# Ordering of the fox attention prologue on VectorE against the query projection, and the score-bank waits in the TensorE page loop

A Trainium2 kernel in raw Bass, reviewed for correctness before it was run.

## The reference

~~~python
import jax, jax.numpy as jnp
from jax import lax
import numpy as np
D_MODEL = 1024
BATCH = 1
SEQ = 256
DEPTH = 2
DEC_BATCH = 8
DEC_SEQ = 8
PAST_LEN = 1024
PAGE_SIZE = 128
N_A = DEPTH // 2
N_B = DEPTH - N_A
GLA_HEADS = 4
GLA_DK = D_MODEL // 2
GLA_DV = D_MODEL
GLA_DKH = GLA_DK // GLA_HEADS
GLA_DVH = GLA_DV // GLA_HEADS
GLA_GATE_RANK = 16
GLA_GATE_TAU = 16.0
GLA_CHUNK = 64
GLA_IN = 2 * GLA_DK + 2 * GLA_DV + GLA_GATE_RANK
FOX_HEADS = 8
FOX_HD = D_MODEL // FOX_HEADS
FOX_DIM = FOX_HEADS * FOX_HD
FOX_BLOCK_Q = 128
FOX_BF_MIN = 2.0
FOX_BF_MAX = 12.0
KV_OUT = 2 * FOX_DIM + FOX_HEADS
N_EXPERTS = 64
TOP_K = 8
N_GROUPS = 8
TOPK_GROUPS = 4
D_EXPERT = 256
D_SHARED = 256
ROUTED_SCALE = 2.5
EXPERT_BLOCK = 128
DEEPNORM_ALPHA = (2 * DEPTH) ** 0.25
DEEPNORM_BETA = (8 * DEPTH) ** -0.25
LN_EPS = 1e-5
RMS_EPS = 1e-6
kernel_name = 'yoco_gla_fox_moe_decoder_step'
def _layer_norm(x, g, b):
    xf = x.astype(jnp.float32)
    xc = xf - jnp.mean(xf, -1, keepdims=True)
    var = jnp.mean(xc * xc, -1, keepdims=True)
    return (xc * lax.rsqrt(var + LN_EPS) * g.astype(jnp.float32) + b.astype(jnp.float32)).astype(x.dtype)
def _gla_chunked(q, k, v, log_a, s0):
    B, T, H, dk = q.shape
    dv = v.shape[-1]
    c = min(GLA_CHUNK, T)
    n = -(-T // c)
    pad = n * c - T
    def blocks(a):
        a = jnp.pad(a, ((0, 0), (0, pad), (0, 0), (0, 0)))
        return a.reshape(B, n, c, H, a.shape[-1]).transpose(1, 0, 3, 2, 4)
    qb, kb, vb, ab = blocks(q), blocks(k), blocks(v), blocks(log_a)
    bcum = jnp.cumsum(ab, axis=3)
    causal = jnp.tril(jnp.ones((c, c), dtype=bool))
    def step(S, inp):
        qc, kc, vc, bc = inp
        b_last = bc[:, :, -1:, :]
        q_dec = qc * jnp.exp(bc)
        k_dec = kc * jnp.exp(-bc)
        inter = jnp.einsum('bhcd,bhde->bhce', q_dec, S)
        att = jnp.where(causal, jnp.einsum('bhcd,bhsd->bhcs', q_dec, k_dec), 0.0)
        intra = jnp.einsum('bhcs,bhse->bhce', att, vc)
        S_new = S * jnp.exp(b_last[:, :, 0, :, None]) + jnp.einsum('bhsd,bhse->bhde', kc * jnp.exp(b_last - bc), vc)
        return S_new, inter + intra
    S_T, o = lax.scan(step, s0, (qb, kb, vb, bcum))
    o = o.transpose(1, 0, 3, 2, 4).reshape(B, n * c, H, dv)[:, :T]
    return o, S_T
def _gla_mixer(u, s0, w_in, w_a2, b_a, norm_g, w_o):
    B, T, _ = u.shape
    p = u @ w_in
    q, k, v, g, a_lr = jnp.split(p, [GLA_DK, 2 * GLA_DK, 2 * GLA_DK + GLA_DV, 2 * GLA_DK + 2 * GLA_DV], axis=-1)
    log_a = jax.nn.log_sigmoid((a_lr @ w_a2 + b_a).astype(jnp.float32)) / GLA_GATE_TAU
    qh = q.astype(jnp.float32).reshape(B, T, GLA_HEADS, GLA_DKH) * (GLA_DKH ** -0.5)
    kh = k.astype(jnp.float32).reshape(B, T, GLA_HEADS, GLA_DKH)
    vh = v.astype(jnp.float32).reshape(B, T, GLA_HEADS, GLA_DVH)
    o, s_T = _gla_chunked(qh, kh, vh, log_a.reshape(B, T, GLA_HEADS, GLA_DKH), s0.astype(jnp.float32))
    o = o * lax.rsqrt(jnp.mean(o * o, -1, keepdims=True) + RMS_EPS) * norm_g.astype(jnp.float32)
    o = o.reshape(B, T, GLA_DV) * jax.nn.silu(g.astype(jnp.float32))
    return o.astype(u.dtype) @ w_o, s_T
def _shared_kv(x, silu_c, kv_w_mod, kv_b_mod, kv_w, fox_b_f):
    B, T, _ = x.shape
    m = (silu_c @ kv_w_mod + kv_b_mod)[:, None, :]
    sh, sc = jnp.split(m, 2, axis=-1)
    p = (x * (1 + sc) + sh) @ kv_w
    k = p[..., :FOX_DIM].reshape(B, T, FOX_HEADS, FOX_HD)
    v = p[..., FOX_DIM:2 * FOX_DIM].reshape(B, T, FOX_HEADS, FOX_HD)
    logf = jax.nn.log_sigmoid(p[..., 2 * FOX_DIM:].astype(jnp.float32) + fox_b_f.astype(jnp.float32))
    return k, v, logf
def _fox_context(k_new, v_new, logf_new, past):
    f_new = jnp.cumsum(logf_new, axis=1)
    if past is None:
        return k_new, v_new, f_new, f_new, 0
    k_past, v_past, logf_past = past
    lf = logf_past.astype(jnp.float32)
    suffix = lax.cumsum(lf, axis=1, reverse=True) - lf
    k_all = jnp.concatenate([k_past.astype(k_new.dtype), k_new], axis=1)
    v_all = jnp.concatenate([v_past.astype(v_new.dtype), v_new], axis=1)
    return k_all, v_all, f_new, jnp.concatenate([-suffix, f_new], axis=1), k_past.shape[1]
def _forgetting_attention(q, k, v, fq, fk, q_off):
    Tq, hd = q.shape[1], q.shape[3]
    scale = hd ** -0.5
    outs = []
    for a in range(0, Tq, FOX_BLOCK_Q):
        b = min(a + FOX_BLOCK_Q, Tq)
        nk = q_off + b
        s = jnp.einsum('bqhd,bkhd->bhqk', q[:, a:b], k[:, :nk], preferred_element_type=jnp.float32) * scale
        s = s + jnp.swapaxes(fq[:, a:b], 1, 2)[..., None] - jnp.swapaxes(fk[:, :nk], 1, 2)[:, :, None, :]
        mask = jnp.arange(nk)[None, :] <= (q_off + jnp.arange(a, b))[:, None]
        p = jax.nn.softmax(jnp.where(mask, s, -jnp.inf), axis=-1)
        outs.append(jnp.einsum('bhqk,bkhd->bqhd', p.astype(v.dtype), v[:, :nk], preferred_element_type=jnp.float32))
    return jnp.concatenate(outs, axis=1)
def _fox_mixer(u, ctx, w_q, w_o):
    k, v, fq, fk, q_off = ctx
    B, T, _ = u.shape
    q = (u @ w_q).reshape(B, T, FOX_HEADS, FOX_HD)
    o = _forgetting_attention(q, k, v, fq, fk, q_off)
    return o.reshape(B, T, FOX_DIM).astype(u.dtype) @ w_o
def _swiglu(x, wg, wu, wd):
    return (jax.nn.silu(x @ wg) * (x @ wu)) @ wd
def _route(xf, w_router, router_bias):
    N = xf.shape[0]
    s = jax.nn.sigmoid((xf @ w_router).astype(jnp.float32))
    sb = s + router_bias.astype(jnp.float32)
    g_score = lax.top_k(sb.reshape(N, N_GROUPS, N_EXPERTS // N_GROUPS), 2)[0].sum(-1)
    _, g_idx = lax.top_k(g_score, TOPK_GROUPS)
    g_mask = (g_idx[..., None] == jnp.arange(N_GROUPS)).any(axis=1)
    e_mask = jnp.repeat(g_mask, N_EXPERTS // N_GROUPS, axis=1)
    _, idx = lax.top_k(jnp.where(e_mask, sb, -jnp.inf), TOP_K)
    w = jnp.take_along_axis(s, idx, axis=-1)
    w = w / jnp.sum(w, -1, keepdims=True) * ROUTED_SCALE
    return idx, w
def _routed_experts(xf, idx, w, w_gate, w_up, w_down):
    N, D = xf.shape
    M = N * TOP_K
    flat_e = idx.reshape(-1)
    order = jnp.argsort(flat_e)
    se = flat_e[order]
    counts = jnp.bincount(flat_e, length=N_EXPERTS)
    padded = (counts + EXPERT_BLOCK - 1) // EXPERT_BLOCK * EXPERT_BLOCK
    pad_end = jnp.cumsum(padded)
    pad_start = pad_end - padded
    grp_start = jnp.cumsum(counts) - counts
    dest = pad_start[se] + jnp.arange(M) - grp_start[se]
    n_blocks = -(-M // EXPERT_BLOCK) + N_EXPERTS
    R = n_blocks * EXPERT_BLOCK
    row_tok = jnp.zeros((R,), jnp.int32).at[dest].set((order // TOP_K).astype(jnp.int32))
    row_w = jnp.zeros((R,), jnp.float32).at[dest].set(w.reshape(-1)[order])
    block_e = jnp.minimum(jnp.searchsorted(pad_end, jnp.arange(n_blocks) * EXPERT_BLOCK, side='right'), N_EXPERTS - 1)
    def block_fn(args):
        toks, e = args
        xb = xf[toks]
        return _swiglu(xb, w_gate[e], w_up[e], w_down[e])
    yb = lax.map(block_fn, (row_tok.reshape(n_blocks, EXPERT_BLOCK), block_e))
    return jax.ops.segment_sum(yb.reshape(R, D) * row_w[:, None], row_tok, num_segments=N)
def _moe(u, router_w, router_bias, w_gate, w_up, w_down, sh_gate, sh_up, sh_down):
    B, T, D = u.shape
    xf = u.reshape(B * T, D)
    idx, w = _route(xf, router_w, router_bias)
    routed = _routed_experts(xf, idx, w, w_gate, w_up, w_down)
    return (routed.astype(u.dtype) + _swiglu(xf, sh_gate, sh_up, sh_down)).reshape(B, T, D)
def _trunk(x, c, gla_s0, past, W):
    silu_c = jax.nn.silu(c.astype(jnp.float32)).astype(x.dtype)
    new_gla = []
    ctx = None
    for l in range(DEPTH):
        mod = (silu_c @ W['ada_w'][l] + W['ada_b'][l])[:, None, :]
        sh_a, sc_a, g_a, sh_m, sc_m, g_m = jnp.split(mod, 6, axis=-1)
        u = x * (1 + sc_a) + sh_a
        if l < N_A:
            out, s_T = _gla_mixer(u, gla_s0[l], W['gla_w_in'][l], W['gla_w_a2'][l], W['gla_b_a'][l],
                                  W['gla_norm_g'][l], W['gla_w_o'][l])
            new_gla.append(s_T)
        else:
            out = _fox_mixer(u, ctx, W['fox_w_q'][l - N_A], W['fox_w_o'][l - N_A])
        x = _layer_norm(DEEPNORM_ALPHA * x + (1 + g_a) * out, W['ln_g'][l, 0], W['ln_b'][l, 0])
        u = x * (1 + sc_m) + sh_m
        y = _moe(u, W['router_w'][l], W['router_bias'][l], W['exp_w_gate'][l], W['exp_w_up'][l],
                 W['exp_w_down'][l], W['sh_w_gate'][l], W['sh_w_up'][l], W['sh_w_down'][l])
        x = _layer_norm(DEEPNORM_ALPHA * x + (1 + g_m) * y, W['ln_g'][l, 1], W['ln_b'][l, 1])
        if l == N_A - 1:
            k_new, v_new, logf_new = _shared_kv(x, silu_c, W['kv_w_mod'], W['kv_b_mod'], W['kv_w'], W['fox_b_f'])
            ctx = _fox_context(k_new, v_new, logf_new, past)
    return x, jnp.stack(new_gla), k_new, v_new, logf_new
def setup_inputs(seed: int = 0) -> dict:
    key = jax.random.key(seed)
    ks = jax.random.split(key, 32)
    f32 = jnp.float32
    def nrm(i, shape, scale=1.0):
        return jax.random.normal(ks[i], shape, f32) * scale
    n_pages = PAST_LEN // PAGE_SIZE
    n_used = DEC_BATCH * n_pages
    n_phys = n_used + max(n_used // 4, 1)
    d = D_MODEL
    head_bias = jnp.linspace(FOX_BF_MIN, FOX_BF_MAX, FOX_HEADS, dtype=f32)
    return {
        'x_prompt': nrm(0, (BATCH, SEQ, d)),
        'x_sample': nrm(1, (DEC_BATCH, DEC_SEQ, d)),
        'c_prompt': nrm(2, (BATCH, d)),
        'c_sample': nrm(3, (DEC_BATCH, d)),
        'state_gla': nrm(4, (N_A, DEC_BATCH, GLA_HEADS, GLA_DKH, GLA_DVH), 0.5),
        'cache_k': nrm(5, (n_phys, PAGE_SIZE, FOX_HEADS, FOX_HD)),
        'cache_v': nrm(6, (n_phys, PAGE_SIZE, FOX_HEADS, FOX_HD)),
        'cache_logf': jax.nn.log_sigmoid(head_bias + nrm(7, (n_phys, PAGE_SIZE, FOX_HEADS), 0.5)),
        'page_table': jax.random.permutation(ks[8], n_phys)[:n_used].reshape(DEC_BATCH, n_pages).astype(jnp.int32),
        'gla_w_in': nrm(9, (N_A, d, GLA_IN), d ** -0.5),
        'gla_w_a2': nrm(10, (N_A, GLA_GATE_RANK, GLA_DK), GLA_GATE_RANK ** -0.5),
        'gla_b_a': nrm(11, (N_A, GLA_DK), 0.1),
        'gla_norm_g': 1.0 + nrm(12, (N_A, GLA_DVH), 0.02),
        'gla_w_o': nrm(13, (N_A, GLA_DV, d), GLA_DV ** -0.5 * DEEPNORM_BETA),
        'kv_w_mod': nrm(14, (d, 2 * d), 0.1 * d ** -0.5),
        'kv_b_mod': nrm(15, (2 * d,), 0.01),
        'kv_w': nrm(16, (d, KV_OUT), d ** -0.5),
        'fox_b_f': head_bias + nrm(17, (FOX_HEADS,), 0.1),
        'fox_w_q': nrm(18, (N_B, d, FOX_DIM), d ** -0.5),
        'fox_w_o': nrm(19, (N_B, FOX_DIM, d), FOX_DIM ** -0.5 * DEEPNORM_BETA),
        'ada_w': nrm(20, (DEPTH, d, 6 * d), 0.1 * d ** -0.5),
        'ada_b': nrm(21, (DEPTH, 6 * d), 0.01),
        'ln_g': 1.0 + nrm(22, (DEPTH, 2, d), 0.02),
        'ln_b': nrm(23, (DEPTH, 2, d), 0.01),
        'router_w': nrm(24, (DEPTH, d, N_EXPERTS), d ** -0.5),
        'router_bias': nrm(25, (DEPTH, N_EXPERTS), 0.01),
        'exp_w_gate': nrm(26, (DEPTH, N_EXPERTS, d, D_EXPERT), d ** -0.5),
        'exp_w_up': nrm(27, (DEPTH, N_EXPERTS, d, D_EXPERT), d ** -0.5),
        'exp_w_down': nrm(28, (DEPTH, N_EXPERTS, D_EXPERT, d), D_EXPERT ** -0.5 * DEEPNORM_BETA),
        'sh_w_gate': nrm(29, (DEPTH, d, D_SHARED), d ** -0.5),
        'sh_w_up': nrm(30, (DEPTH, d, D_SHARED), d ** -0.5),
        'sh_w_down': nrm(31, (DEPTH, D_SHARED, d), D_SHARED ** -0.5 * DEEPNORM_BETA),
    }
def reference(x_prompt, x_sample, c_prompt, c_sample, state_gla, cache_k, cache_v, cache_logf, page_table,
              gla_w_in, gla_w_a2, gla_b_a, gla_norm_g, gla_w_o, kv_w_mod, kv_b_mod, kv_w, fox_b_f,
              fox_w_q, fox_w_o, ada_w, ada_b, ln_g, ln_b, router_w, router_bias,
              exp_w_gate, exp_w_up, exp_w_down, sh_w_gate, sh_w_up, sh_w_down):
    W = dict(gla_w_in=gla_w_in, gla_w_a2=gla_w_a2, gla_b_a=gla_b_a, gla_norm_g=gla_norm_g, gla_w_o=gla_w_o,
             kv_w_mod=kv_w_mod, kv_b_mod=kv_b_mod, kv_w=kv_w, fox_b_f=fox_b_f, fox_w_q=fox_w_q, fox_w_o=fox_w_o,
             ada_w=ada_w, ada_b=ada_b, ln_g=ln_g, ln_b=ln_b, router_w=router_w, router_bias=router_bias,
             exp_w_gate=exp_w_gate, exp_w_up=exp_w_up, exp_w_down=exp_w_down,
             sh_w_gate=sh_w_gate, sh_w_up=sh_w_up, sh_w_down=sh_w_down)
    s0_prompt = jnp.zeros((N_A, x_prompt.shape[0], GLA_HEADS, GLA_DKH, GLA_DVH), jnp.float32)
    y_prompt, gla_prompt, k_prompt, v_prompt, logf_prompt = _trunk(x_prompt, c_prompt, s0_prompt, None, W)
    db, n_pages = page_table.shape
    past_len = n_pages * PAGE_SIZE
    past = (cache_k[page_table].reshape(db, past_len, FOX_HEADS, FOX_HD),
            cache_v[page_table].reshape(db, past_len, FOX_HEADS, FOX_HD),
            cache_logf[page_table].reshape(db, past_len, FOX_HEADS))
    y_sample, gla_sample, k_sample, v_sample, logf_sample = _trunk(x_sample, c_sample, state_gla, past, W)
    return (y_prompt, y_sample, gla_prompt, gla_sample, k_prompt, v_prompt, logf_prompt, k_sample, v_sample, logf_sample)
_drawn_inputs = setup_inputs
def setup_inputs(seed=0):
    import zlib
    import numpy as np
    out = dict(_drawn_inputs(seed))
    spreads = {}
    factors = {'kv_b_mod': 3.894}
    for name, (base, spread) in spreads.items():
        noise = np.random.default_rng([zlib.crc32(name.encode()), seed]).standard_normal(out[name].shape)
        drawn = base * np.exp(spread * noise) if base else spread * noise
        out[name] = __import__('jax').numpy.asarray(drawn.astype(out[name].dtype))
    for name, factor in factors.items():
        out[name] = (out[name] * factor).astype(out[name].dtype)
    return out
~~~

## The kernel before

This version failed with a data race:

~~~text
RaceCondition: Single-core race (core 0)
READ(work) without proper synchronization with prior op WRITE(work) which is Activation instruction #360, but this READ is only synchronized with Activation instructions through #347.
Prior Instruction I-2657 : ACT Activation wait:S[lin_full2]>=18 out=[dt.float32@work_set+2560:[[12200, 128], [1, 320]]] in=[dt.float32@bank5_set:[[512, 128], [1, 320]], 0, 0.08838834764831845, 0] func=ActivationFunctionType.Copy  update:S[lin_free2]++1
Current Instruction I-5342 : DVE TensorCopy wait:S[fqc_loaded]>=128 out=[dt.float32@work_set+10368:[[12200, 128], [32, 4], [1, 8]]] in=[dt.float32@work_set+2816:[[12200, 128], [320, 4], [1, 8]]]  update:S[dve_step]++1
~~~

Parts that the change does not touch are left out, as marked.

~~~python
from contextlib import ExitStack
import concourse.bass as bass
import numpy as np
from concourse import mybir
F32 = mybir.dt.float32
I32 = mybir.dt.int32
ALU = mybir.AluOpType
ACT = mybir.ActivationFunctionType
AX = mybir.AxisListType.X
ds = bass.ds
P = 128
D = 1024
KT = D // P
SEQ, DB, DT = 256, 8, 8
TOK = SEQ + DB * DT
COMB_DVE = 384
SHARED_FROM = 7
SHARED_TO = SHARED_FROM + 9
TILES = [(0, 128), (128, 128), (256, 64)]
ST = 2
GH, GK, GV, RANK, CHUNK = 4, 128, 256, 16, 64
GD = GH * GK
TAU = 16.0
FH, HD = 8, 128
PAGES, PAGE = 8, 128
PAST = PAGES * PAGE
CTX = PAST + DT
NE, TOPK, NG, TOPG, FE = 64, 8, 8, 4, 256
CAP = 64
BLOCKS = TOK // CAP
OVER = (TOK * TOPK) // (CAP + 1)
OVER_PEELED = 2
OVER_GROUPS = OVER // 8 + 1
OVER_LIST = 8 * (OVER_GROUPS + 1)
ALPHA = 4.0 ** 0.25
LN_EPS, RMS_EPS = 1e-5, 1e-6
ROUTED = 2.5
NOBODY = 1 << 13
NEG = -1e30
ADA_N = 28
W_IN_N = 3072
FIRST_ADA = 4
ADA_DIRECT = 4
GLA_FIRST = 4
ADA_AFTER = [2] * GLA_FIRST
ADA_IN_TILE = 5
ADA_IN_SAMPLE = ADA_N - FIRST_ADA - sum(ADA_AFTER) - 2 * ADA_IN_TILE
UNIT = 2048
UNITS = 9
MOD_CHUNK = {("shift_a", 0): 0, ("scale_a", 0): 2, ("gate_a", 0): 4, ("shift_m", 0): 6, ("scale_m", 0): 8,
# ... lines 51 to 113 left out
SMALL_LOADS = 6
Y_STORED = [[(l + 1) * len(range(s, NE, 3)) for s in range(3)] for l in range(2)]
KV_SLOTS = [((j, t), 3 * j + t if j < 2 else (6 + j - 2 if t == 2 else None)) for j in range(4) for t in range(3)]
GROUPS = 2 * DB
INPUTS = ["x_prompt", "x_sample", "c_prompt", "c_sample", "state_gla", "cache_k", "cache_v", "cache_logf",
# ... lines 119 to 121 left out
COLUMN_CHUNKS = {"ada_w": 512, "kv_w_mod": 512, "gla_w_in": 512, "gla_w_o": 512, "kv_w": 512, "fox_w_q": 512,
# ... lines 123 to 143 left out
OUTPUTS = [("y_prompt", (1, SEQ, D)), ("y_sample", (DB, DT, D)), ("gla_prompt", (1, 1, GH, GK, GV)),
# ... lines 145 to 147 left out
def hybrid_trunk_step(nc, W, O):
    ctx = ExitStack()
    sems = {}
    def sem(name):
        if name not in sems:
            sems[name] = ctx.enter_context(nc.semaphore(name))
        return sems[name]
    def sb(name, shape, dt=F32):
        return ctx.enter_context(nc.sbuf_tensor(name, shape, dt))
    def scratch(name, shape, dt=F32):
        return nc.dram_tensor(name, shape, dt)
    def dram(ap, offset, dims):
        return bass.AP(tensor=ap.tensor, offset=offset, ap=dims)
    with ctx:
# ... lines 162 to 210 left out
        psum = [ctx.enter_context(nc.psum_tensor(f"bank{i}", [P, 512], F32)) for i in range(8)]
# ... lines 212 to 333 left out
        for g in range(GROUPS):
            fox_pe += ["ps_full"] + ["ogT_full"] * (g >= 2) + ["pt_full"] * (3 * (g >= 1)) + ["p_turned", "po_full"]
            fox_act += ["exp_ready"] * (g >= 1) + ["p_exp_ready"] + ["pt_act"] * (2 * (g >= 1))
            fox_act += ["p_T_ready", "o_prompt_done"]
            fox_dve += ["p_max_ready"] + ["og_done"] * (g >= 2) + ["pt_dve"] * (g >= 1) + ["p_norm_ready", "sc_half"]
            fox_dve += ["og_ready"] * (g >= 1) + ["kn_ready"] * (g + 1 < GROUPS) + ["max_ready"]
        fox_pe += ["ogT_full"] + ["pt_full"] * 3 + ["ogT_full"]
# ... lines 341 to 375 left out
        plan_jobs += [("comb", 0, t) for t in range(3)]
        plan_jobs += [("kv", j, t) for j in range(4) for t in range(3)] + [("w_q", h) for h in range(FH)]
        plan_jobs += [("fox_wo", j, t) for t in range(3) for j in range(2)]
        plan_jobs += [("comb", 1, t) for t in range(3)]
# ... lines 380 to 399 left out
        def plan():
# ... lines 401 to 430 left out
            for j in range(2):
                wr.take(("w_q", j), 2, last_use(lin, ("w_q", 4 * j + 3)))
            wr.at(0)
            for half in range(2):
# ... lines 435 to 451 left out
        NSUB = 4
# ... lines 453 to 498 left out
        def _(sp):
# ... lines 500 to 588 left out
            for j in range(2):
                load_linear(("w_q", j), W["fox_w_q"], j)
            sp.wait_ge(sem("small_loaded"), 16 * SMALL_LOADS)
            load_pages(0, True)
# ... lines 593 to 598 left out
        def _(pool):
# ... lines 600 to 777 left out
            with pool.Fori(1, DB) as b:
                for s in range(2):
                    pool.wait_ge(sem("sc_ready"), b * 2 + (s - 1))
                    fetch_bias(b, s)
                    pool.wait_ge(fo_full, b * 2 + (s - 1))
# ... lines 783 to 786 left out
        SI = {s: n for n, s in enumerate(stages)}
# ... lines 788 to 790 left out
        def _(act):
# ... lines 792 to 999 left out
            def experts(l):
# ... lines 1001 to 1012 left out
                def stored_before(e, s, i):
                    n = (i if s < 2 else i - 1) if not isinstance(e, int) else e // 3
                    n = n + before_l[s]
                    return None if isinstance(n, int) and n == 0 else n * 16
                for e in range(3):
                    one(e, e, 0, first=(e == 0))
# ... lines 1019 to 1116 left out
            for h in range(FH):
                lin.wait_full(act, ("w_q", h))
                act.activation(qT[:, h, :], psum[lin.bank(("w_q", h))][:, 0:TOK], ACT.Copy, scale=HD ** -0.5)\
                   .then_inc(lin.is_free(("w_q", h)), 1)
            wait(act, "table_full", 4)
            load_mod(2, mgate, "gate_a", 1, sem("gate_loaded"))
# ... lines 1123 to 1186 left out
        def _(dve):
# ... lines 1188 to 1467 left out
            def experts(l):
# ... lines 1469 to 1512 left out
                for e in range(15, 60):
                    if e % 3 == 0 and shared_step(e // 3)[0] == 0:
                        shared_hidden(l, shared_step(e // 3)[1])
                    one(e, e % 3)
# ... lines 1517 to 1521 left out
                    elif e == 43:
                        spread_weights()
                    elif 24 <= e < 43 and (e - 24) % 5 < 4:
                        list_rest((e - 24) // 5, 2 * ((e - 24) % 5))
                    elif e == 44:
                        dve.nop().then_inc(signal("over_listed"), 1)
                    elif e in (50, 51) and l == 0:
                        fold_norm(1, 2, e - 50)
                    elif e > 56:
# ... lines 1531 to 1587 left out
                    dve.wait_ge(sem("ln_done"), 3 * (2 * l + 1) + 3)
            moe_front(0)
            experts(0)
            overflow(0)
            combine(0, 2)
            turn.wait_full(dve, ("kv", 2, 1))
            modulate(3)
            for j in range(2):
                for t in range(3):
                    t0, r = TILES[t]
                    job = ("kT", j, t)
                    turn.wait_full(dve, job)
                    src = psum[turn.bank(job)][:, :].rearrange("p (h n) -> p h n", h=4)[:, :, 0:r]
                    dst = kTp[:, 4 * j:4 * j + 4, t0:t0 + r] if t < ST else kTs[:, 4 * j:4 * j + 4, :]
                    dve.tensor_copy(dst, src).then_inc(turn.is_free(job), 1)
            turn.wait_drained(dve, ("kT", 1, 2))
            wait(dve, "lf_full", 1)
            run.do(dve.memset(lf[:, :, :], 0.0))
            run.do(dve.memset(lf_t[:, :, :], 0.0))
            run.settle()
            for t in range(3):
                r = tile_rows(t)
                run.do(tt(lf[0:r, t, :], psum[(2, 6, 7)[t]][0:r, 0:FH], b_f[0:r, :], ALU.add))
            run.settle()
            stt(lf_t[:, :, :], lf[:, :, :], -1.0, lf[:, :, :], ALU.mult, ALU.min).then_inc(signal("lf_neg_ready"), 1)
            wait(dve, "lf_log_ready", 1)
            stt(lf[:, :, :], lf[:, :, :], 0.0, lf_t[:, :, :], ALU.min, ALU.subtract).then_inc(signal("lf_ready"), 1)
            wait(dve, "f_full", 1)
            run.do(dve.tensor_copy(f_p[:, 0, :], psum[2][:, 64:64 + FH]))
            run.do(dve.tensor_copy(f_p[:, 1, :], psum[6][:, 64:64 + FH]))
            run.do(ts(nf_s[0:64, :], psum[7][0:64, 64:64 + FH], -1.0, None, ALU.mult))
            run.do(dve.tensor_copy(f_s[0:64, :], psum[7][0:64, 64:64 + FH]))
            run.settle()
            dve.nop().then_inc(signal("f_ready"), 1)
            wait(dve, "fT_full", 1)
            dve.tensor_copy(fT, psum[7][0:FH, 0:SEQ]).then_inc(signal("fT_ready"), 1)
            dve.wait_ge(sem("consts_ready"), 2)
            for n in range(4):
                dve.wait_ge(sem(f"kv_out{n}"), 32)
            turn.wait_full(dve, ("fox", 2, 1))
            own_mask = causal[:, :].unsqueeze(1).to_broadcast([P, 2, P])
            for n in range(4):
                heads = slice(2 * n, 2 * n + 2)
                bias = psum[(2, 6, 3, 4)[n]][:, :].rearrange("p (h n) -> p h n", h=2)
                wait(dve, "table_full", n + 1)
                run.do(dve.tensor_copy(seen_bias[:, heads, 0:P], bias[:, :, 0:P]))
                run.do(tt(seen_bias[:, heads, P:SEQ], bias[:, :, P:SEQ], own_mask, ALU.add))
                run.do(tt(own_bias[:, heads, :], bias[:, :, 0:P], own_mask, ALU.add))
            run.settle()
            dve.nop().then_inc(signal("table_ready"), 1)
            dve.wait_ge(sem("fox_cleared"), 1)
            dve.wait_ge(sem("fqc_loaded"), 128)
            def prompt_softmax(g):
                h, qt = divmod(g, 2)
                nk = P * (qt + 1)
                wait(dve, "ps_full", g + 1)
                if g:
                    wait(dve, "p_turned", g)
                bias = seen_bias[:, h, :] if qt else own_bias[:, h, :]
                run.run(stt(p_sc[:, 0:nk], psum[6][:, 0:nk], f_p[:, qt, h:h + 1], bias, ALU.add, ALU.add))
                dve.tensor_reduce(stat[:, 52:53], p_sc[:, 0:nk], AX, ALU.max, negate=True)\
                   .then_inc(signal("p_max_ready"), 1)
            def prompt_norm(g):
                wait(dve, "p_exp_ready", g + 1)
                run.run(dve.reciprocal(stat[:, 60:61], stat[:, 56:57]))
                ts(p_norm, ident[:, :], stat[:, 60:61], None, ALU.mult).then_inc(signal("p_norm_ready"), 1)
            def prepare(g):
                b, s = divmod(g, 2)
                run.do(dve.tensor_copy(qz[:, s, :, 0:DT], qT[:, 4 * s:4 * s + 4, SEQ + b * DT:SEQ + (b + 1) * DT]))
                dve.tensor_copy(kn[:, s, :, :], kTs[:, 4 * s:4 * s + 4, b * DT:(b + 1) * DT])\
                   .then_inc(signal("kn_ready"), 1)
                run.settle()
            def keys_turned(g, j):
                dve.wait_ge(kt_full, 8 * g + j + 1)
                if 8 * g + j >= 4:
                    dve.wait_ge(sem("s_full"), 8 * g + j - 3)
                dve.tensor_copy(kt_sb[:, j % 4, :], psum[1][:, :]).then_inc(sem("kt_dve"), 1)
            def new_probs_turned(g):
                wait(dve, "pt_full", 3 * g + 3)
                dve.tensor_copy(pTn[0:DT, :], psum[7][0:DT, P:2 * P]).then_inc(signal("pt_dve"), 1)
            def group_out(g):
                s = g % 2
                dve.wait_ge(fo_full, g + 1)
                run.run(dve.reciprocal(stat[:, 20 + s:21 + s], stat[:, 18 + s:19 + s]))
                if g >= 2:
                    wait(dve, "ogT_full", g - 1)
                ts(og[:, s, :], psum[7][:, 256:256 + HD], stat[:, 20 + s:21 + s], None, ALU.mult)\
                    .then_inc(signal("og_ready"), 1)
            def out_turned(g):
                b, s = divmod(g, 2)
                wait(dve, "ogT_full", g + 1)
                dve.tensor_copy(uT[:, 4 * s:4 * s + 4, SEQ + b * DT:SEQ + (b + 1) * DT],
                                psum[7][:, 384:512].rearrange("p (i n) -> p i n", i=4)[:, :, 0:DT])\
                   .then_inc(signal("og_done"), 1)
            def old_scores(g):
                b, s = divmod(g, 2)
                dve.wait_ge(sem(f"bias_fetched{s}"), 64 * (b + 1))
                run.do(tt(key_bias[s][:, PAST:], key_bias[s][:, PAST:], causal8[:, :], ALU.add))
                dve.wait_ge(sem("s_full"), 8 * g + 4)
                if g:
                    wait(dve, "pt_full", 3 * g)
                stt(sc[:, 0:512], psum[2][:, :], fqc[:, g:g + 1], key_bias[s][:, 0:512], ALU.add, ALU.add)\
                    .then_inc(signal("sc_half"), 1)
                run.settle()
                wait(dve, "sc_half", g + 1)
                run.run(dve.tensor_reduce(stat[:, 16:17], sc[:, 0:512], AX, ALU.max, negate=True))
            def new_scores(g):
                s = g % 2
                dve.wait_ge(sem("s_full"), 8 * g + 8)
                run.run(stt(sc[:, 512:1024], psum[3][:, :], fqc[:, g:g + 1], key_bias[s][:, 512:1024], ALU.add, ALU.add))
                stt(sc[:, PAST:], psum[7][:, 0:DT], fqc[:, g:g + 1], key_bias[s][:, PAST:], ALU.add, ALU.add)\
                    .then_inc(sem("sc_ready"), 1)
                dve.wait_ge(sem("sc_ready"), g + 1)
                run.run(dve.tensor_reduce(stat[:, 17:18], sc[:, 512:CTX], AX, ALU.max, negate=True))
                tt(stat[:, 16:17], stat[:, 16:17], stat[:, 17:18], ALU.min).then_inc(signal("max_ready"), 1)
            prepare(0)
            for g in range(GROUPS):
                keys_turned(g, 1)
                prompt_softmax(g)
                if g >= 2:
                    out_turned(g - 2)
                keys_turned(g, 3)
                if g:
                    new_probs_turned(g - 1)
                keys_turned(g, 5)
                prompt_norm(g)
                old_scores(g)
                keys_turned(g, 7)
                if g:
                    group_out(g - 1)
                if g + 1 < GROUPS:
                    prepare(g + 1)
                new_scores(g)
            out_turned(GROUPS - 2)
            new_probs_turned(GROUPS - 1)
            group_out(GROUPS - 1)
            out_turned(GROUPS - 1)
            residual(2, "fox_wo", 4)
            moe_front(1)
            experts(1)
            overflow(1)
            combine(1)
        @block.tensor
        def _(pe):
            mm = pe.matmul
            def turn_tile(stage, t):
                r = tile_rows(t)
                u_ready(pe, stage, t)
                for half in range(2):
                    job = (stage, t, half)
                    turn.wait_free(pe, job)
                    for i in range(4):
                        c = 4 * half + i
                        ins = pe.transpose(psum[turn.bank(job)][:, i * P:i * P + r],
                                           u[0:r, t, c:D:KT], ident[0:r, 0:r])
                    ins.then_inc(turn.is_full(job), 1)
            def turn_stage(stage):
                for t in range(3):
                    turn_tile(stage, t)
                turn.wait_drained(pe, (stage, 2, 1))
            def product(job, t, unit):
                t0, r = TILES[t]
                lin.wait_free(pe, job)
                for c in range(KT):
                    for cols, out in lin_pieces(job, t):
                        ins = mm(out, uT[:, c, t0:t0 + r], ring_pair(unit)[:, c, cols],
                                 start=(c == 0), stop=(c == KT - 1), skip_group_check=(t == ST))
                ins.then_inc(lin.is_full(job), 1)
            def linear(name, j):
                unit = weights_landed(pe, (name, j))
                for t in range(3):
                    product((name, j, t), t, unit)
            def projection(name):
                units = [weights_landed(pe, (name, j)) for j in range(2)]
                for t in range(3):
                    for j in range(2):
                        product((name, j, t), t, units[j])
            def ada(n):
                unit = weights_landed(pe, ("ada", n))
                adas.wait_free(pe, n)
                for c in range(KT):
                    for i in range(4):
                        ins = mm(psum[adas.bank(n)][32 * i:32 * i + 32, 0:P], cT[:, c, :],
                                 ring_pair(unit)[:, c, i * P:(i + 1) * P], start=(c == 0), stop=(c == KT - 1),
                                 tile_position=(0, 32 * i), skip_group_check=True)
                ins.then_inc(adas.is_full(n), 1)
            pe.wait_ge(sem("consts_ready"), 1)
            wait(pe, "c_silu", 1)
            for c in range(KT):
                ins = pe.transpose(psum[7][:, c * 16:c * 16 + 9], ln[0:9, 1, c:D:KT], ident[0:9, 0:9])
            ins.then_inc(signal("c_turned"), 1)
            wait(pe, "cT_ready", 1)
            def spread_rows(n):
                wait(pe, "ada_added", n + 1)
                if n:
                    pe.wait_ge(sem("row_taken"), n)
                for i in range(4):
                    cols = slice(i * P, (i + 1) * P)
                    mm(psum[6][:, cols], row_of[:, i, :], ada_out[:, n % 4, :], start=True, stop=True)
                    ins = mm(psum[7][0:DB * DT, cols], rows_of[:, i, :, :].rearrange("p b j -> p (b j)"),
                             ada_out[:, n % 4, :], start=True, stop=True)
                ins.then_inc(sem("row_full"), 1)
            def suffix(n):
                lin.wait_free(pe, ("suf", n))
                for page in range(PAGES - 1, 4 * n - 1, -1):
                    width = min(512, (page + 1) * P - n * 512)
                    first = (PAGES - 1 - page) * P + n * 512
                    ins = mm(psum[lin.bank(("suf", n))][0:64, 0:width], lf_pages[:, 0, page * 64:(page + 1) * 64],
                             later[:, first:first + width], start=(page == PAGES - 1), stop=(page == 4 * n),
                             skip_group_check=True)
                ins.then_inc(lin.is_full(("suf", n)), 1)
            ada(0)
            ada(1)
            pe.wait_ge(sem("rows_placed"), 1)
            spread_rows(0)
            pe.wait_ge(sem("lf_loaded"), 16)
            for h in range(FH):
                ins = pe.transpose(psum[turn.bank(("lf",))][:, h * 64:(h + 1) * 64], mgate[0:64, 0, h:D:FH],
                                   ident[0:64, 0:64])
            ins.then_inc(turn.is_full(("lf",)), 1)
            ada(2)
            spread_rows(1)
            turn.wait_freed(pe, ("lf",))
            suffix(0)
            ada(3)
            spread_rows(2)
            spread_rows(3)
            suffix(1)
            pe.wait_ge(sem("consts_ready"), 2)
            turn_stage("gla")
            ada_left = iter(range(FIRST_ADA, ADA_N))
# ... lines 1819 to 1838 left out
            for t, (t0, r) in enumerate(TILES):
# ... lines 1840 to 1870 left out
                def o_part(h, lhsT, rhs, start=False, stop=False):
                    return mm(psum[6 + h // 2][0:r, (h % 2) * GV:(h % 2 + 1) * GV], lhsT, rhs,
                              start=start and h % 2 == 0, stop=stop, skip_group_check=True)
                def update(h, lhsT, rhs, bank=0):
                    return mm(psum[bank + h // 2][:, (h % 2) * GV:(h % 2 + 1) * GV], lhsT, rhs, start=True, stop=True)
# ... lines 1876 to 1962 left out
            def shared_part(l, step, t):
                t0, r = TILES[t]
                n = 3 * l + t
                if step == 0:
# ... lines 1967 to 1970 left out
                    for c in range(KT):
                        for cols, *outs in shared_pieces(t):
                            for w, out in zip((sh_gate, sh_up), outs):
                                ins = mm(out, uT[:, c, t0:t0 + r], w[:, c, cols], start=(c == 0 and w is sh_gate),
                                         stop=(c == KT - 1), skip_group_check=True)
                    ins.then_inc(signal("sh_gu_full"), 1)
# ... lines 1977 to 2058 left out
            def overflow(l):
                done = sem(f"over_pe{l}")
                def body(j):
# ... lines 2062 to 2066 left out
                    for kk in range(KT):
                        half, jj = divmod(kk, 4)
                        for c in range(2):
                            for a, w in enumerate((ov_gate, ov_up)):
                                ins = mm(psum[1][64 * c:64 * c + 64, a * P:(a + 1) * P],
                                         xT[:, 1, jj * P + 64 * half:jj * P + 64 * half + 64],
                                         w.rearrange("p a (k n) -> p (a k) n", n=FE)
                                         [:, kk, c * P:(c + 1) * P], start=(kk == 0 and a == 0),
                                         stop=(kk == KT - 1), skip_group_check=True)
                    ins.then_inc(done, 1)
                    pe.wait_ge(sem(f"over_dve{l}"), j * 3 + 2)
                    turn_hidden(1, done)
                    pe.wait_ge(sem(f"over_dve{l}"), j * 3 + 3)
                    down(1, ov_down, done)
                over_blocks(pe, body)
            def combine(l):
                wait(pe, "diag_ready", l + 1)
                wait(pe, "over_placed", l + 1)
                pe.wait_ge(sem("y_ready"), NE * (l + 1))
                for t in range(3):
                    r = tile_rows(t)
                    job = ("comb", l, t)
                    lin.wait_free(pe, job)
                    for half in range(2):
                        n = 2 * t + half
                        pe.wait_ge(sem(f"pairs_loaded{n}"), 16 * (l + 1))
                        for j in range(4):
                            ends = dict(start=(half + j == 0), stop=(half == 1 and j == 3))
                            mm(psum[(2, 6, 7)[t]][0:r, 0:512 - COMB_DVE], diag[t][:, 4 * half + j, :],
                               y_pairs[n][0:r, j, COMB_DVE:512], **ends)
                            ins = mm(psum[lin.bank(job)][0:r, :], diag[t][:, 4 * half + j, :],
                                     y_pairs[n][0:r, j, 512:1024], **ends)
                        ins.then_inc(lin.is_full(job) if half else sem("pairs_half"), 1)
            moe_front(0)
            experts(0)
            overflow(0)
            combine(0)
            turn_stage("kv")
            pe.wait_ge(sem("router_loaded"), 48)
            for t, (t0, r) in enumerate(TILES):
                for c in range(KT):
                    ins = mm(psum[(2, 6, 7)[t]][0:r, 0:FH], uT[:, c, t0:t0 + r], w_small[:, c, 0:FH],
                             start=(c == 0), stop=(c == KT - 1))
            ins.then_inc(signal("lf_full"), 1)
            def turn_new_keys(j, t):
                slot = (3 * j + t) % 4
                r = tile_rows(t)
                lin.wait_freed(pe, ("kv", j, t))
                job = ("kT", j, t)
                turn.wait_free(pe, job)
                for i in range(4):
                    ins = pe.transpose(psum[turn.bank(job)][:, i * P:i * P + r],
                                       kv_rows[0:r, slot, i * P:(i + 1) * P], ident[0:r, 0:r])
                ins.then_inc(turn.is_full(job), 1)
            for j in range(4):
                unit = weights_landed(pe, ("kv", j))
                for t in range(3):
                    product(("kv", j, t), t, unit)
                    n = 3 * j + t - 1
                    if 0 <= n < 6:
                        turn_new_keys(n // 3, n % 3)
            turn_stage("fox")
            wait(pe, "lf_ready", 1)
            mm(psum[2][:, 64:64 + FH], upto[:, :], lf[:, 0, :], start=True, stop=True)
            mm(psum[6][:, 64:64 + FH], ones[:, :], lf[:, 0, :], start=True, stop=False)
            mm(psum[6][:, 64:64 + FH], upto[:, :], lf[:, 1, :], start=False, stop=True)
            mm(psum[7][0:64, 64:64 + FH], upto8[:, :], lf[0:64, 2, :], start=True, stop=True).then_inc(signal("f_full"), 1)
            wait(pe, "f_ready", 1)
            for t in range(2):
                ins = pe.transpose(psum[7][0:FH, t * P:(t + 1) * P], f_p[:, t, :], ident[:, :])
            ins.then_inc(signal("fT_full"), 1)
            for h in range(FH):
                if h == 2:
                    wait(pe, "fT_ready", 1)
                    pe.wait_ge(sem("fox_cleared"), 1)
                    turn.wait_drained(pe, ("fox", 2, 1))
                    for n in range(4):
                        for i in range(2):
                            ins = mm(psum[(2, 6, 3, 4)[n]][:, i * SEQ:(i + 1) * SEQ], selneg[:, 2 * n + i, :],
                                     fT[:, 0:SEQ], start=True, stop=True)
                        ins.then_inc(signal("table_full"), 1)
                j, i = divmod(h, 4)
                unit = weights_landed(pe, ("w_q", j))
                job = ("w_q", h)
                lin.wait_free(pe, job)
                for c in range(KT):
                    ins = mm(psum[lin.bank(job)][:, 0:TOK], ring_pair(unit)[:, c, i * P:(i + 1) * P], uT[:, c, :],
                             start=(c == 0), stop=(c == KT - 1))
                ins.then_inc(lin.is_full(job), 1)
            lin.wait_drained(pe, ("w_q", 7))
            turn.wait_drained(pe, ("kT", 1, 2))
            wait(pe, "table_ready", 1)
            def prompt_scores(g):
                h, qt = divmod(g, 2)
                nk = P * (qt + 1)
                if g:
                    wait(pe, "o_prompt_done", g)
                mm(psum[6][:, 0:nk], qT[:, h, qt * P:(qt + 1) * P], kTp[:, h, 0:nk], start=True, stop=True)\
                    .then_inc(signal("ps_full"), 1)
            def prompt_turn(g):
                wait(pe, "p_norm_ready", g + 1)
                for a in range(g % 2 + 1):
                    ins = mm(psum[6][:, SEQ + a * P:SEQ + (a + 1) * P], p_sc[:, a * P:(a + 1) * P], p_norm,
                             start=True, stop=True)
                ins.then_inc(signal("p_turned"), 1)
            def prompt_values(g):
                h, qt = divmod(g, 2)
                wait(pe, "p_T_ready", g + 1)
                for a in range(qt + 1):
                    ins = mm(psum[6][:, 0:P], vp[:, a, h * HD:(h + 1) * HD], p_T[:, a, :],
                             start=(a == 0), stop=(a == qt))
                ins.then_inc(signal("po_full"), 1)
            def turn_keys(g, j):
                b, s = divmod(g, 2)
                if s == 0:
                    pe.wait_ge(sem(f"k_landed{j}"), 16 * (b + 1))
                if 4 * g + j // 2:
                    pe.wait_ge(sem(("kt_act", "kt_dve")[j % 2]), 4 * g + j // 2)
                for i in range(4):
                    ins = pe.transpose(psum[j % 2][:, i * P:(i + 1) * P],
                                       key_page(j)[:, (4 * s + i) * P:(4 * s + i + 1) * P], ident[:, :])
                ins.then_inc(kt_full, 1)
            def page_scores(g, j):
                s = g % 2
                pe.wait_ge(sem(("kt_act", "kt_dve")[j % 2]), 4 * g + j // 2 + 1)
                if j == 0:
                    wait(pe, "kn_ready", g + 1)
                if g and j % 4 == 0:
                    wait(pe, "sc_half", g) if j == 0 else pe.wait_ge(sem("sc_ready"), g)
                for i in range(4):
                    ins = mm(psum[2 + j // 4][32 * i:32 * i + 32, (j % 4) * P:(j % 4 + 1) * P], qz[:, s, i, :],
                             kt_sb[:, j % 4, i * P:(i + 1) * P], start=True, stop=True, tile_position=(0, 32 * i),
                             skip_group_check=True)
                ins.then_inc(sem("s_full"), 1)
            def new_scores(g):
                s = g % 2
                if g >= 2:
                    wait(pe, "og_done", g - 1)
                for i in range(4):
                    mm(psum[7][32 * i:32 * i + 32, 0:DT], qz[:, s, i, :], kn[:, s, i, :], start=True, stop=True,
                       tile_position=(0, 32 * i), skip_group_check=True)
            def turn_probs(g):
                wait(pe, "exp_ready", g + 1)
                for half in range(2):
                    for a in range(4):
                        ins = pe.transpose(psum[5 - half][:, a * P:(a + 1) * P],
                                           sc[:, (4 * half + a) * P:(4 * half + a + 1) * P], ident[:, :])
                    ins.then_inc(signal("pt_full"), 1)
                pe.transpose(psum[7][0:DT, P:2 * P], sc[:, PAST:CTX], ident[:, :]).then_inc(signal("pt_full"), 1)
            def values(g):
                b, s = divmod(g, 2)
                pe.wait_ge(sem(f"v_landed{s}"), 16 * PAGES * (b + 1))
                pe.wait_ge(sem(f"vn_fetched{s}"), 16 * (b + 1))
                wait(pe, "pt_act", 2 * g + 2)
                wait(pe, "pt_dve", g + 1)
                for a in range(PAGES):
                    for i in range(4):
                        mm(psum[7][32 * i:32 * i + 32, 256:256 + HD], pT[:, a, 32 * i:32 * i + 32],
                           ring_pair(2 * s)[:, a, i * P:(i + 1) * P], start=(a == 0), stop=False,
                           tile_position=(0, 32 * i), skip_group_check=True)
                for i in range(4):
                    ins = mm(psum[7][32 * i:32 * i + 32, 256:256 + HD], pTn[0:DT, 32 * i:32 * i + 32],
                             vn[0:DT, s, i * P:(i + 1) * P], start=False, stop=True,
                             tile_position=(0, 32 * i), skip_group_check=True)
                ins.then_inc(fo_full, 1)
            def turn_out(g):
                wait(pe, "og_ready", g + 1)
                pe.wait_ge(sem("sc_ready"), min(g + 2, GROUPS))
                pe.transpose(psum[7][:, 384:512], og[:, g % 2, :], ident[:, :]).then_inc(signal("ogT_full"), 1)
            for g in range(GROUPS):
                turn_keys(g, 0)
                turn_keys(g, 1)
                prompt_scores(g)
                turn_keys(g, 2)
                if g >= 2:
                    turn_out(g - 2)
                page_scores(g, 0)
                turn_keys(g, 3)
                page_scores(g, 1)
                turn_keys(g, 4)
                page_scores(g, 2)
                new_scores(g)
                if g:
                    turn_probs(g - 1)
                turn_keys(g, 5)
                page_scores(g, 3)
                prompt_turn(g)
                turn_keys(g, 6)
                page_scores(g, 4)
                turn_keys(g, 7)
                page_scores(g, 5)
                if g:
                    values(g - 1)
                prompt_values(g)
                page_scores(g, 6)
                page_scores(g, 7)
            turn_out(GROUPS - 2)
            units = [weights_landed(pe, ("fox_wo", j)) for j in range(1)]
            wait(pe, "o_prompt_done", GROUPS)
            product(("fox_wo", 0, 0), 0, units[0])
            turn_probs(GROUPS - 1)
            units.append(weights_landed(pe, ("fox_wo", 1)))
            product(("fox_wo", 1, 0), 0, units[1])
            values(GROUPS - 1)
            product(("fox_wo", 0, 1), 1, units[0])
            turn_out(GROUPS - 1)
            product(("fox_wo", 1, 1), 1, units[1])
            wait(pe, "og_done", GROUPS)
            for j in range(2):
                product(("fox_wo", j, 2), 2, units[j])
            moe_front(1)
            experts(1)
            overflow(1)
            combine(1)
def kernel(**inputs):
    import concourse.bacc as bacc
    from concourse.bass_utils import run_bass_kernel_spmd
    nc = bacc.Bacc("TRN2", target_bir_lowering=False, num_devices=1)
    arrays, w, o = {}, {}, {}
    for name, a in laid_out(inputs).items():
        arrays[f"in_{name}"] = a
        w[name] = nc.dram_tensor(f"in_{name}", a.shape, mybir.dt.from_np(a.dtype), kind="ExternalInput").ap()
    for name, shape in OUTPUTS:
        o[name] = nc.dram_tensor(f"out_{name}", shape, F32, kind="ExternalOutput").ap()
    hybrid_trunk_step(nc, w, o)
    r = run_bass_kernel_spmd(nc, [arrays], core_ids=[0])
    return tuple(r.results[0][f"out_{name}"] for name, _ in OUTPUTS)
~~~

## The change

VectorE copies query columns out of `qT` in `prepare(0)`, before it has consumed anything that TensorE produced after the query projection. The change makes VectorE wait until every `w_q` bank has been drained, so the ScalarE copies into `qT` have finished first. In `page_scores`, the conditional expression that chose between the `sc_half` and `sc_ready` waits becomes two plain `if` statements.

~~~diff
--- before.py
+++ after.py
@@ -1699,8 +1699,9 @@
                     .then_inc(sem("sc_ready"), 1)
                 dve.wait_ge(sem("sc_ready"), g + 1)
                 run.run(dve.tensor_reduce(stat[:, 17:18], sc[:, 512:CTX], AX, ALU.max, negate=True))
                 tt(stat[:, 16:17], stat[:, 16:17], stat[:, 17:18], ALU.min).then_inc(signal("max_ready"), 1)
+            lin.wait_drained(dve, ("w_q", FH - 1))
             prepare(0)
             for g in range(GROUPS):
                 keys_turned(g, 1)
                 prompt_softmax(g)
@@ -2190,10 +2191,12 @@
                 s = g % 2
                 pe.wait_ge(sem(("kt_act", "kt_dve")[j % 2]), 4 * g + j // 2 + 1)
                 if j == 0:
                     wait(pe, "kn_ready", g + 1)
-                if g and j % 4 == 0:
-                    wait(pe, "sc_half", g) if j == 0 else pe.wait_ge(sem("sc_ready"), g)
+                if g and j == 0:
+                    wait(pe, "sc_half", g)
+                if g and j == 4:
+                    pe.wait_ge(sem("sc_ready"), g)
                 for i in range(4):
                     ins = mm(psum[2 + j // 4][32 * i:32 * i + 32, (j % 4) * P:(j % 4 + 1) * P], qz[:, s, i, :],
                              kt_sb[:, j % 4, i * P:(i + 1) * P], start=True, stop=True, tile_position=(0, 32 * i),
                              skip_group_check=True)
~~~

## The check

The check is the build for the chip, then a run in the instruction-level simulator with its race detector on. The run must end, and the outputs must be finite and agree with the reference within bounds. The ways it can end:

A. it passes
B. a data race: two accesses to the same memory (SBUF, PSUM or DRAM) that nothing orders, a PSUM bank conflict among them
C. a semaphore race: a wait that different increments can meet, or an increment or clear that is not ordered with a wait and can change what the wait sees
D. deadlock or hang: instructions wait on each other for ever, whether the build finds the cycle, the simulator stops, or the run times out
E. NaN or inf turns up in an output or on the way
F. wrong values: finite, but they differ from the reference by more than the check allows
G. a read of memory that was never written or still holds another tile's data, or an access out of bounds
H. the build refuses the kernel: no space, an operand or instruction that the hardware rules do not allow, or a check of the builder such as low-precision accumulation
I. the chip stops the program with an error

## The review, before the run

**The reported race.** ScalarE writes `qT[:, h, :]` and increments `lin.is_free(("w_q", h))`. `prepare(0)` reads `qT[:, 0:4, 256:264]`. VectorE's earlier `table_full` wait does not cover those copies, because the tables are issued at `if h == 2:`, inside the projection loop. The new `lin.wait_drained(dve, ("w_q", FH - 1))` is the call TensorE already makes before reading all of `qT`. If it waits on every lin bank, as its uses suggest, it covers all eight heads. Every later `prepare(g + 1)` is covered too.

**Deadlock from the new wait.** The eight projections need weights, `uT`, `fT_ready`, `fox_cleared` and the turn banks. VectorE signals `fT_ready` earlier in its program. ScalarE's `qT` copies wait only on `lin` full. Nothing needed comes from `prepare(0)` or later, so there is no cycle. The next lin jobs are `fox_wo`, issued after the group loop, so no later increment can satisfy this wait early.

**The `page_scores` rewrite.** `j` runs 0..7, so `j % 4 == 0` means 0 or 4. The waits and counts are unchanged.

**Signal order.** For each group VectorE issues `p_max_ready`, `og_done`, `pt_dve`, `p_norm_ready`, `sc_half`, `og_ready`, `kn_ready`, `max_ready`, which matches `fox_dve`. The TensorE order matches `fox_pe`, including the tail.

**Buffers in the group loop.**
- `qz`/`kn`: `prepare(g+1)` overwrites the slot of g-1. `old_scores(g)` has already waited `s_full >= 8g+4`, which is past every use by g-1.
- `kt_sb`: the waits `8g+j+1` on `kt_full` and `8g+j-3` on `s_full` give the right slot reuse.
- Bank 2 is released by `sc_half`, and bank 3 by `sc_ready` on the later read.
- `sc`: `pt_full` at 3g follows `exp_ready`, so both the ScalarE and TensorE uses are finished before the overwrite.
- `stat[:, 16:17]`: the same chain orders the rewrite after ScalarE's read.
- Bank 7, g = 1: there is no `og_done` wait, but `turn_keys(1,3)` needs `kt_dve >= 5`. That follows `new_scores(0)` on VectorE.
- Bank 7, g >= 2: `turn_out` waits `og_ready` and `sc_ready`, `new_scores` waits `og_done`, and `values` waits `pt_dve`.
- Bank 6: `o_prompt_done`, `p_norm_ready` and `p_T_ready` serialize it.
- `key_bias`: Pool refetches at `sc_ready >= 2b+s-1`, after the last read of that slot.

**Cross-engine progress.** With kt counts 4g+1..4g+4, `s_full` 8g+4 and 8g+8, and `fo_full` g, the visible VectorE and TensorE orders advance without a cycle. The ScalarE loop is not shown.

**The tail deserves the least trust.** The earlier run stopped at the first `prepare`, so that run never checked this part.
- `turn_out(14)` writes bank 7 and VectorE reads it in `out_turned(14)`. `turn_probs(15)` then writes `psum[7][0:DT, P:2 * P]` with no `og_done >= 15`. The bytes are disjoint, but the bank and quadrant are shared. The Trainium skill's "PSUM — Partial Sum Buffer" calls that a collision even for different addresses. The `fox_wo` product between them makes overlap in time unlikely.
- `turn_probs(15)` fills bank 5 for ScalarE, and `product(("fox_wo", 1, 0), …)` follows before any `pt_act` wait. The trace puts `w_q` 0 on bank 5, lin index 2. A plain rotation over three banks would put `fox_wo` (1,0) there again and overwrite unread probabilities. The bank assignment is not shown, so this stays open.

**Numerics and shapes.** The change touches no data path. The softmax takes the smaller of the two negated maxima, which is the correct combined maximum.

The edit closes the reported race. The remaining doubt is the untested tail and the hidden ScalarE code.

Chances: A 0.57, B 0.27, C 0.02, D 0.05, E 0.01, F 0.05, G 0.01, H 0.01, I 0.01.

Forecast: A

## The result

The version failed with a data race.

~~~text
PsumBankConflict: PSUM bank conflict (core 0): PE WRITE(bank7) and the earlier DVE READ(bank7) both use PSUM bank 7, partitions 0-31, and nothing orders them: the earlier instruction is DVE instruction #1122 and engine PE is only synchronized with DVE instructions through #1121. Two engines may not access one 2048-byte PSUM bank within the same 32-partition quadrant at the same time, reads included and whether or not their bytes overlap (here partitions 0-127 on DVE and 0-7 on PE): the bank is one single-ported RAM per partition and the hardware does not arbitrate. On trn2 the NEFF runs to completion and NRT reports TRAINIUM_NC_ERROR_TYPE_PSUM_COLLISION (NRT_EXEC_COMPLETED_WITH_ERR, code 1004), a colliding read can return corrupted data and a colliding Activation or DVE write is mostly dropped; measured for every pairing of a PE write, an Activation read or write and a DVE read or write in one block, clean across quadrants and across banks. Order the two with a semaphore wait, or put them on different banks. (neuron-cc's scheduler fences such pairs, in a pass concourse does not run; Tile serializes the accesses to each PSUM bank.)
Prior Instruction I-6129 : DVE TensorCopy wait:S[pe_event]>=160 out=[dt.float32@uT_set+312:[[2560, 128], [320, 4], [1, 8]]] in=[dt.float32@bank7_set+384:[[512, 128], [32, 4], [1, 8]]]  update:S[dve_event]++1
Current Instruction I-13468 :  PE Matmult out=[dt.float32@bank7_set+128:[[512, 8], [1, 128]]] in=[dt.float32@ident_set:[[128, 128], [1, 128]], dt.float32@ln_set+1024:[[2048, 128], [1, 8]]] start_tensor_calc=True stop_tensor_calc=True is_transpose=True tile_size=(128, 32) tile_position=(0, 0)  update:S[pe_event]++1
~~~

## The repair

A later version passed the same check. Against the failing version:

~~~diff
--- before.py
+++ after.py
@@ -2209,18 +2209,20 @@
                     mm(psum[7][32 * i:32 * i + 32, 0:DT], qz[:, s, i, :], kn[:, s, i, :], start=True, stop=True,
                        tile_position=(0, 32 * i), skip_group_check=True)
             def turn_probs(g):
                 wait(pe, "exp_ready", g + 1)
                 for half in range(2):
                     for a in range(4):
                         ins = pe.transpose(psum[5 - half][:, a * P:(a + 1) * P],
                                            sc[:, (4 * half + a) * P:(4 * half + a + 1) * P], ident[:, :])
                     ins.then_inc(signal("pt_full"), 1)
+                if g:
+                    wait(pe, "og_done", g)
                 pe.transpose(psum[7][0:DT, P:2 * P], sc[:, PAST:CTX], ident[:, :]).then_inc(signal("pt_full"), 1)
             def values(g):
                 b, s = divmod(g, 2)
                 pe.wait_ge(sem(f"v_landed{s}"), 16 * PAGES * (b + 1))
                 pe.wait_ge(sem(f"vn_fetched{s}"), 16 * (b + 1))
                 wait(pe, "pt_act", 2 * g + 2)
                 wait(pe, "pt_dve", g + 1)
                 for a in range(PAGES):
                     for i in range(4):
~~~

## Why

**The two accesses.** The earlier instruction is a VectorE copy from `bank7_set+384` with shape `[[512, 128], [32, 4], [1, 8]]` into `uT_set+312`. That is the copy in `out_turned`, which reads `psum[7][:, 384:512]` and takes eight columns of each of four blocks. `uT` has rows of 320 columns. Offset 312 is therefore block 0, column 312 = `SEQ` + 7 · `DT`. So b = 7, s = 0 and g = 14, which is `out_turned(GROUPS - 2)`, the first call after VectorE's group loop.

The later instruction is a PE transpose into `bank7_set+128`, partitions 0-7, from eight columns at offset 1024. That is the last transpose of `turn_probs`, which writes `psum[7][0:DT, P:2 * P]` from `sc[:, PAST:CTX]`. Only `turn_probs(GROUPS - 1)` stands after the `turn_out(GROUPS - 2)` that feeds the copy, so g is 15.

The bytes differ: columns 128-255 against 384-511. The bank is the same, and partitions 0-7 lie in a quadrant that the copy reads.

**Why the loop is safe and the tail is not.** In trip g >= 2, TensorE runs `turn_out(g - 2)`, then `new_scores(g)`, then `turn_probs(g - 1)`. `new_scores(g)` holds `wait(pe, "og_done", g - 1)`, so `out_turned(g - 2)` has finished before `turn_probs(g - 1)` touches bank 7. The function relied on its neighbour for that order.

After the loop there is no `new_scores(16)`. The order is `turn_out(14)`, `product(("fox_wo", 0, 0), ...)`, `turn_probs(15)`. On the way TensorE waits for `og_ready` 15, `sc_ready` 16, `o_prompt_done` 16 and `exp_ready` 16, besides the weights and the product's output bank, whose wait code is left out. None of the four follows `out_turned(14)` in the printed code.

The latest VectorE work they can reach is `new_scores(15)`, whose last instruction increments `max_ready`. It stands directly before the copy in VectorE's program. That fits "only synchronized with DVE instructions through #1121" against prior instruction #1122.

**The repair.** It adds `if g:` / `wait(pe, "og_done", g)` before the bank 7 transpose. For g = 15 the wait asks for the fifteenth `og_done`, which is the one of `out_turned(14)`. The missing order is then real, so this is a cure. Inside the loop the wait repeats the count that `new_scores` has already met. For `turn_probs(0)` no `out_turned` has come before.

It adds no cycle. `out_turned(14)` itself waits only for `ogT_full` 15, and TensorE issues that in `turn_out(14)`, earlier in its own order.

**What the change under review did.** Neither of its edits causes this fault. The new `lin.wait_drained(dve, ("w_q", FH - 1))` is aimed at the `prepare(0)` read of `qT`. This run got past that read to the tail, so the first race is no longer reported. The rewrite in `page_scores` keeps the same waits and counts. The tail lines are unchanged from the version before, whose run stopped at an earlier conflict.

**Not settled.** The ScalarE code between `max_ready` and `exp_ready` is left out, so naming #1121 is an inference. No run shows how far apart in time the two accesses are.

## On a chip

It could do harm: the Trainium skill's page "PSUM — Partial Sum Buffer" says the hardware does not arbitrate between engines on one bank and quadrant, raises `PSUM_COLLISION`, and mostly gives a colliding read wrong data, here attention outputs on their way into `uT`. It needs the two to coincide, or nearly so, in time. By the code's order a matmul product and eight transposes stand between `turn_out(14)` and the write, so an overlap looks unlikely, but nothing forbids it and no chip run is shown.

## The review in hindsight

The review named the exact fault and chose another letter. It wrote that `turn_probs(15)` writes bank 7 "with no `og_done >= 15`" and that "the bank and quadrant are shared". It then set this aside with "The `fox_wo` product between them makes overlap in time unlikely" and left B at 0.27.

That was the wrong step: it answered a question of order with an estimate of time. The race detector asks whether a wait orders the pair, and a product issued in between is not a wait. Following TensorE's tail waits to their latest VectorE source would have pointed to B: in the printed code they reach `new_scores(15)` and stop one instruction short of `out_turned(14)`.

Its account of the loop held ("`new_scores` waits `og_done`"), and it saw that the earlier run had never reached the tail. The second tail doubt, `fox_wo` (1,0) over bank 5, was no fault for this check: the later version passed with only the `og_done` wait added. The finding on the new `wait_drained` also held.

## What to carry to other kernels

When a loop is software-pipelined, list for each helper the waits it inherits from its neighbours in the loop body, then check the peeled calls after the loop, where some neighbours are missing. Order PSUM accesses of different engines by bank and 32-partition quadrant, not by bytes, and look for a wait that follows the completion of the earlier access: work in between is not one. When a fix moves a run past its first reported race, check the code after that point afresh, because the stopped run did not test it.
